# A change to a kernel

A Trainium2 kernel in Tile. Each change is traced through the code before it is run; then its result is given, and at the end why.

## The inputs

From the reference program:

~~~python
D_MODEL = 1024
BATCH = 1
SEQ = 2048
DEPTH = 1
D_PLE = 256
GRID_W = 64
D_SSM = 512
SSM_GROUP = 16
N_SSM_GROUPS = D_SSM // SSM_GROUP
SSM_STATE = 64
DT_MIN = 1e-3
DT_MAX = 1e-1
D_NA = 512
NA_HEADS = 8
NA_HEAD_DIM = D_NA // NA_HEADS
NA_ROWS_MAX = 8
NA_COLS = 16
D_MIX = D_SSM + D_NA
D_IN_PROJ = 2 * D_SSM + 4 * D_NA
EPS = 1e-6
kernel_name = "hybrid_s5_natten_sandwich_ple_encoder"
_drawn_inputs = setup_inputs
def setup_inputs(seed: int = 0) -> dict:
    key = jax.random.key(seed)
    ks = jax.random.split(key, 24)
    f32 = jnp.float32
    G, P, H = N_SSM_GROUPS, SSM_STATE, SSM_GROUP
    nrm = lambda kk, shape, s: jax.random.normal(kk, shape, f32) * s
    n_idx = jnp.arange(P, dtype=f32)
    return {
        "x": nrm(ks[0], (BATCH, SEQ, D_MODEL), 1.0),
        "p": nrm(ks[1], (DEPTH, BATCH, SEQ, D_PLE), 1.0),
        "norm_pre": 1.0 + nrm(ks[2], (DEPTH, D_MODEL), 0.02),
        "norm_post": 1.0 + nrm(ks[3], (DEPTH, D_MODEL), 0.02),
        "w_in": nrm(ks[4], (DEPTH, D_MODEL, D_IN_PROJ), D_MODEL ** -0.5),
        "ssm_a_re": -0.5 + nrm(ks[5], (DEPTH, 2, G, P), 0.01),
        "ssm_a_im": math.pi * n_idx + nrm(ks[6], (DEPTH, 2, G, P), 0.01),
        "ssm_log_dt": jax.random.uniform(ks[7], (DEPTH, 2, G), f32,
                                         minval=math.log(DT_MIN), maxval=math.log(DT_MAX)),
        "ssm_b_re": nrm(ks[8], (DEPTH, 2, G, P, H), H ** -0.5),
        "ssm_b_im": nrm(ks[9], (DEPTH, 2, G, P, H), H ** -0.5),
        "ssm_c_re": nrm(ks[10], (DEPTH, 2, G, H, P), P ** -0.5),
        "ssm_c_im": nrm(ks[11], (DEPTH, 2, G, H, P), P ** -0.5),
        "ssm_d": nrm(ks[12], (DEPTH, G, H), 1.0),
        "w_glu": nrm(ks[13], (DEPTH, D_SSM, D_SSM), D_SSM ** -0.5),
        "b_glu": nrm(ks[14], (DEPTH, D_SSM), 0.01),
        "na_rpb": nrm(ks[15], (DEPTH, NA_HEADS, 2 * NA_ROWS_MAX - 1, 2 * NA_COLS - 1), 0.02),
        "w_out": nrm(ks[16], (DEPTH, D_MIX, D_MODEL), D_MIX ** -0.5),
        "w_ple": nrm(ks[17], (DEPTH, D_PLE, D_MODEL), D_PLE ** -0.5),
        "ple_norm": 1.0 + nrm(ks[18], (DEPTH, D_MODEL), 0.02),
        "w_ple_gate": nrm(ks[19], (DEPTH, D_MODEL, D_MODEL), D_MODEL ** -0.5),
    }
def setup_inputs(seed=0):
    import zlib
    import numpy as np
    out = dict(_drawn_inputs(seed))
    spreads = {}
    factors = {'norm_post': 15.007,
     'ssm_a_re': 200.0,
     'b_glu': 8.0,
     'na_rpb': 8.0,
     'ple_norm': 110.069,
     'ssm_b_re': 2.847,
     'ssm_b_im': 2.842,
     'ssm_c_re': 2.823,
     'ssm_c_im': 2.821}
    for name, (base, spread) in spreads.items():
        noise = np.random.default_rng([zlib.crc32(name.encode()), seed]).standard_normal(out[name].shape)
        drawn = base * np.exp(spread * noise) if base else spread * noise
        out[name] = __import__('jax').numpy.asarray(drawn.astype(out[name].dtype))
    for name, factor in factors.items():
        out[name] = (out[name] * factor).astype(out[name].dtype)
    return out
~~~

## The kernel

This version passes the check below. Parts that the changes do not touch are left out, as marked.

~~~python
import itertools
import math
from contextlib import ExitStack
import numpy as np
import concourse.bass as bass
import concourse.tile as tile
from concourse import mybir
F32 = mybir.dt.float32
F32R = mybir.dt.float32r
I32 = mybir.dt.int32
AF = mybir.ActivationFunctionType
ALU = mybir.AluOpType
PSUM = bass.MemoryType.PSUM
DRAM = bass.MemoryType.DRAM
S = 2048
DM = 1024
KT = DM // 128
G = 32
H = 16
T = 8
FAC = T + 1
OUT = T + 2
CHP = 2 * T + 3
NTAB = CHP + 12
NCH = S // T
GB = 2
NB = G // GB
GD = 2 * GB
EPS = 1e-6
RATE = (10.3, 12.3)
STEPS = 64
AHEAD = 12
REACH = 1
LAG_TURN, LAG_WEIGH = 2, 3
BIG = 1e30
SWAP = [(i + 16) % 32 for i in range(32)]
MAGIC = 12582912.0
TWO_PI = 2.0 * math.pi
def ap_of(t, offset, dims):
    return bass.AP(t.tensor, t.offset + offset, dims)
class Layer:
    def __init__(self, ctx, tc, a):
        self.ctx, self.tc, self.nc, self.a = ctx, tc, tc.nc, a
    def rsqrt_small(self, pool, v, shape, tag):
        nc = self.nc
        r = pool.tile(shape, F32, tag=tag + "r", name=tag + "r")
        t = pool.tile(shape, F32, tag=tag + "t", name=tag + "t")
        i = pool.tile(shape, I32, tag=tag + "i", name=tag + "i")
        nc.vector.tensor_scalar(i, v.bitcast(I32), 1, None, ALU.arith_shift_right)
        nc.vector.tensor_scalar(r.bitcast(I32), i, -1, 0x5F3759DF, ALU.mult, ALU.add)
        for _ in range(3):
            nc.vector.tensor_mul(t, r, r)
            nc.vector.scalar_tensor_tensor(t, t, -0.5, v, ALU.mult, ALU.mult)
            nc.vector.scalar_tensor_tensor(r, t, 1.5, r, ALU.add, ALU.mult)
        return r
    def slot(self, tag, n, shape=(128, 4096), dt=F32):
        return self.xp.tile(list(shape), dt, tag=tag, name=n, bufs={"A": 5, "B": 2, "C": 1}[tag])
    class Ring:
        def __init__(self, slot, off, shape, n):
            self.size = math.prod(shape)
            self.views = [self.shaped(slot[:, off + i * self.size : off + (i + 1) * self.size], shape) for i in range(n)]
            self.at = -1
        @staticmethod
        def shaped(v, shape):
            names = "abcd"[: len(shape)]
            return v.rearrange(f"p ({' '.join(names)}) -> p {' '.join(names)}", **dict(zip(names, shape)))
        def __add__(self, other):
            self.views = self.views + other.views
            return self
        def __call__(self):
            self.at = (self.at + 1) % len(self.views)
            return self.views[self.at]
    def setup(self):
        nc, tc, a, ctx = self.nc, self.tc, self.a, self.ctx
        self.const = ctx.enter_context(tc.tile_pool(name="const", bufs=1))
        self.dram = ctx.enter_context(tc.tile_pool(name="dram", bufs=1, space=DRAM))
        c = self.const
        self.ps = ctx.enter_context(tc.tile_pool(name="ps", bufs=1, space=PSUM))
        self.xp = ctx.enter_context(tc.tile_pool(name="xp", bufs=1))
        self.rp = ctx.enter_context(tc.tile_pool(name="rp", bufs=1))
        self.nbank = -1
        self.ident = c.tile([128, 128], F32, name="ident")
        self.gpre = c.tile([128, KT], F32, name="gpre")
        d = self.dram
        self.u_scr = [d.tile([128, T, NCH], F32, name=f"u_scr{m}") for m in range(4)]
        self.y_scr = [d.tile([4, 128, T, 64], F32, name=f"y_scr{b}") for b in range(4)]
        self.q_scr = [d.tile([128, S], F32, name=f"q_scr{m}") for m in range(4)]
        self.kk_scr = [d.tile([128, S], F32, name=f"kk_scr{m}") for m in range(4)]
        self.v_scr = [d.tile([4, 4, 128, 128], F32, name=f"v_scr{m}") for m in range(4)]
        self.zn_scr = [d.tile([128, 4, 512], F32, name=f"zn_scr{b}") for b in range(4)]
        self.zs_scr = [d.tile([128, 4, 512], F32, name=f"zs_scr{b}") for b in range(4)]
        self.k_scr = [d.tile([H, GB, 240], F32, name=f"k_scr{n}") for n in range(NB)]
        self.tab_scr = d.tile([128, NB, NTAB, 2, GD], F32, name="tab_scr")
        self.ys_scr = [d.tile([128, 4, 512], F32, name=f"ys_scr{b}") for b in range(4)]
        self.yn_scr = [d.tile([128, 4, 512], F32, name=f"yn_scr{b}") for b in range(4)]
        self.o_scr = [d.tile([128, DM], F32, name=f"o_scr{t}") for t in range(16)]
    def load_x(self, b):
        nc, a = self.nc, self.a
        th, tl = ("AA", "AA", "AB", "BC")[b]
        self.xh.append(self.slot(th, f"xh{b}", (128, KT, 512), F32R))
        self.xl.append(self.slot(tl, f"xl{b}", (128, KT, 512), F32R))
        xl, xh = self.xl[b], self.xh[b]
        xt = a["xT"].rearrange("(k p) t -> p k t", p=128)
        for kp in range(KT // 2):
            sl = slice(2 * kp, 2 * kp + 2)
            xr = self.xs.tile([128, 2, 512], F32, tag="xr", name="xr", bufs=3)
            nc.sync.dma_start(xr, xt[:, sl, 512 * b : 512 * b + 512])
            for e in range(2):
                k = 2 * kp + e
                g = self.gpre[:, k : k + 1]
                nc.scalar.activation(xh[:, k, :], xr[:, e, :], AF.Copy, scale=g)
                nc.vector.scalar_tensor_tensor(xl[:, k, :], xr[:, e, :], g, xh.bitcast(F32)[:, k, :], ALU.mult, ALU.subtract)
            yield
    def row_scale(self, b):
        nc = self.nc
        var = self.xs.tile([128, 4], F32, tag="var", name="var", bufs=2)
        for i in range(4):
            t = 512 * b + 128 * i
            xn = self.xs.tile([128, DM], F32, tag="xn", name="xn", bufs=2)
            nc.sync.dma_start(xn, self.a["x"][t : t + 128, :])
            nc.scalar.activation(xn, xn, AF.Square, accum_out=var[:, i : i + 1])
        nc.vector.tensor_scalar(var, var, 1.0 / DM, EPS, ALU.mult, ALU.add)
        r = self.rsqrt_small(self.xs, var, [128, 4], "rx")
        pb = self.ps2("pt")
        for i in range(4):
            nc.tensor.matmul(
                pb[:, 128 * i : 128 * i + 128], r[:, i : i + 1].to_broadcast([128, 128]), self.ident, start=True, stop=True
            )
        nc.scalar.copy(self.rbc[:, 512 * b : 512 * b + 512], pb)
    def w_tiles(self, pool):
        return [pool.tile([128, KT, 128], F32R, tag=t, name=t) for t in ("wh", "wl")]
    def load_half(self, w, col, half, mul=1.0):
        nc = self.nc
        wh, wl = w
        sl = slice(4 * half, 4 * half + 4)
        wr = self.rp.tile([128, 4, 128], F32, tag="raw", name="wr", bufs=2)
        nc.sync.dma_start(wr, self.a["w_in"].rearrange("(k p) c -> p k c", p=128)[:, sl, col : col + 128])
        nc.scalar.mul(wh[:, sl], wr, mul)
        nc.vector.scalar_tensor_tensor(wl[:, sl], wr, mul, wh.bitcast(F32)[:, sl], ALU.mult, ALU.subtract)
    def load_w(self, col, pool=None, mul=1.0):
        w = self.w_tiles(pool or self.wp)
        for half in range(2):
            self.load_half(w, col, half, mul)
        return w
    def dense(self, *args, **kw):
        return self.run_steps(self.dense_steps(*args, **kw))
    @staticmethod
    def run_steps(steps):
        while True:
            try:
                next(steps)
            except StopIteration as e:
                return e.value
    def dense_steps(self, w, b, banks=4, tag=None):
        nc = self.nc
        wh, wl = w
        ps = self.bank(banks) if tag is None else self.tagged(tag)
        n = 0
        for k in range(KT):
            for st, mv in ((wh, self.xh[b]), (wh, self.xl[b]), (wl, self.xh[b])):
                nc.tensor.matmul(ps, st[:, k, :], mv[:, k, :], start=n == 0, stop=n == 3 * KT - 1)
                n += 1
                yield
        return ps
    def bank(self, n=3):
        self.nbank = (self.nbank + 1) % n
        return self.tagged(("pm", "pm", "pm", "pv")[self.nbank])
    def tagged(self, t):
        return self.ps.tile([128, 512], F32, tag=t, name="pd", bufs={"pm": 3, "pv": 1}.get(t, 2))
    def ps2(self, tag):
        return self.ps.tile([128, 512], F32, tag=tag, name="p_" + tag, bufs=2)
    def project(self, col, evac):
        w = self.load_w(col, mul=0.125 if 1024 <= col < 1536 else 1.0)
        for b in range(4):
            evac(b, self.dense(w, b), self.rbc[:, 512 * b : 512 * b + 512])
    def start(self):
        nc, a = self.nc, self.a
        w = [self.w_tiles(self.xs if m == 2 else self.wp) for m in range(3)]
        x = self.load_x(0)
        for half in range(2):
            for m in range(3):
# ... lines 182 to 184 left out
                if m != 1:
                    next(x, None)
        nc.sync.dma_start(self.ident, a["ident"])
        self.ssm_tables()
        for b in range(4):
            if b:
                self.run_steps(self.load_x(b))
            self.row_scale(b)
            ps = [self.dense(w[m], b, tag=("pv", "qk", "qk")[m] if b % 2 else "pm") for m in range(3)]
            for m in range(3):
                self.ev_u(m)(b, ps[m], self.rbc[:, 512 * b : 512 * b + 512])
    def ev_u(self, m):
        def f(b, ps, rb):
            nc = self.nc
            t = self.ev.tile([128, T, 64], F32, tag="ev", name="ev_u")
            nc.vector.tensor_mul(
                t[:, ::-1, :], ps.rearrange("p (c t) -> p t c", t=T), rb.rearrange("p (c t) -> p t c", t=T)
            )
            nc.sync.dma_start(self.u_scr[m][:, :, 64 * b : 64 * b + 64], t)
        return f
    def ev_z(self, scr, m, mul):
        def f(b, ps, rb):
            nc = self.nc
            t = self.ev.tile([128, 512], F32, tag="ev", name="ev_z")
            nc.vector.scalar_tensor_tensor(t, ps, mul, rb, ALU.mult, ALU.mult)
            th = self.ev.tile([128, 512], F32, tag="ev", name="ev_th")
            nc.scalar.activation(th, t, AF.Tanh, scale=0.5 / mul)
            nc.vector.scalar_tensor_tensor(t, th, 1.0, t, ALU.add, ALU.mult)
            nc.sync.dma_start(scr[b][:, m], t)
        return f
    def ev_q(self, m):
        def f(b, ps, rb):
            nc = self.nc
            t = self.ev.tile([128, 512], F32, tag="ev", name="ev_q")
            v = lambda z: z.rearrange("p (r j c) -> p j r c", j=4, c=16)
            nc.vector.tensor_mul(t.rearrange("p (j r c) -> p j r c", j=4, c=16), v(ps), v(rb))
            nc.sync.dma_start(self.q_scr[m][:, 512 * b : 512 * b + 512], t)
        return f
    def rotated(self, t, ps, rb):
        nc = self.nc
        v = lambda x: x.rearrange("p (r c) -> p r c", c=64)
        nc.vector.tensor_mul(v(t)[:, :, 0:56], v(ps)[:, :, 8:64], v(rb)[:, :, 8:64])
        nc.vector.tensor_mul(v(t)[:, :, 56:64], v(ps)[:, :, 0:8], v(rb)[:, :, 0:8])
    def rot_rows(self, b):
        for lo in (0, 4):
            row = (8 * b + lo - 4) % 32
            yield slice(64 * lo, 64 * lo + 256), slice(64 * row, 64 * row + 256)
    def ev_k(self, m):
        def f(b, ps, rb):
            nc = self.nc
            t = self.ev.tile([128, 512], F32, tag="ev", name="ev_k")
            self.rotated(t, ps, rb)
            for s, d in self.rot_rows(b):
                nc.sync.dma_start(self.kk_scr[m][:, d], t[:, s])
        return f
    def ev_v(self, m):
        def f(b, ps, rb):
            nc = self.nc
            t = self.ev.tile([128, 4, 8, 16], F32, tag="ev", name="ev_v")
            n3 = lambda x: x[:, 0:512].rearrange("p (r c) -> p r c", c=64)[:, :, 8:56].rearrange("p r (j c) -> p j r c", c=16)
            w3 = lambda x: ap_of(x, 56, [list(x.ap[0]), [64, 8], [-56, 2], [1, 8]])
            nc.vector.tensor_mul(t[:, 0:3], n3(ps), n3(rb))
            nc.vector.tensor_mul(t[:, 3].rearrange("p r (h c) -> p r h c", h=2), w3(ps), w3(rb))
# ... lines 248 to 250 left out
            vt = self.ev.tile([128, 4, 128], F32, tag="ev", name="ev_vt")
# ... lines 252 to 254 left out
            nc.sync.dma_start(v[b, 0:64], vt[64:128])
        return f
    def ssm_tables(self):
        nc, a = self.nc, self.a
        E, V = nc.gpsimd, nc.vector
        N = 2 * G
        p, c = self.gt, self.st
        def new(tag):
            return p.tile([128, N], F32, tag=tag, name=tag)
        ar, ai, ld = new("ar"), new("ai"), new("ld")
        nc.sync.dma_start(ar, a["a_re"])
        nc.sync.dma_start(ai, a["a_im"])
        nc.sync.dma_start(ld, ap_of(a["log_dt"], 0, [[0, 128], [1, N]]))
        sgn = c.tile([128, 1], F32, name="sgn")
        nc.sync.dma_start(sgn, a["sgn"])
        nsgn = c.tile([128, 1], F32, name="nsgn")
        E.tensor_scalar(nsgn, sgn, -1.0, 1.0, ALU.mult, ALU.mult)
        hpi = c.tile([128, 1], F32, name="hpi")
        E.memset(hpi, math.pi / 2)
        dt, mag, phi, k, t1, t2 = new("dt"), new("mag"), new("phi"), new("kk"), new("t1"), new("t2")
        nc.scalar.activation(dt, ld, AF.Exp)
        E.tensor_mul(t1, dt, ar)
        nc.scalar.activation(mag, t1, AF.Exp)
        E.tensor_mul(phi, dt, ai)
        E.tensor_scalar(k, phi, 1.0 / TWO_PI, MAGIC, ALU.mult, ALU.add)
        E.tensor_scalar(k, k, MAGIC, 1.0, ALU.subtract, ALU.mult)
        c1 = 6.28125
        c2 = float((np.float32(TWO_PI - c1).view(np.int32) & np.int32(-4096)).view(np.float32))
        c3 = float(np.float32(TWO_PI - c1 - c2))
        for cc in (c1, c2, c3):
            E.tensor_scalar(t1, k, -cc, 1.0, ALU.mult, ALU.mult)
            E.tensor_add(phi, phi, t1)
        lim = float(np.float32(3.1415925))
        V.tensor_scalar(phi, phi, lim, -lim, ALU.min, ALU.max)
        sin, cos, ab = new("sin"), new("cos"), new("ab")
        nc.scalar.activation(sin, phi, AF.Sin)
        V.tensor_scalar(ab, phi, -1.0, None, ALU.mult)
        V.tensor_max(ab, ab, phi)
        nc.scalar.activation(cos, ab, AF.Sin, scale=-1.0, bias=hpi)
        tab = self.slot("C", "tab")[:, : NB * NTAB * 2 * GD].rearrange("p (n k r g) -> p n k r g", n=NB, k=NTAB, r=2)
        w = lambda t: t.rearrange("p (n g) -> p n g", n=NB)
        ent = lambda k0, n, ri: tab[:, :, k0 : k0 + n, ri, :]
        one = lambda k0, ri: tab[:, :, k0, ri, :]
        rpt = lambda k0, n, ri: ap_of(tab, (k0 * 2 + ri) * GD, [list(tab.ap[0]), [NTAB * 2 * GD, NB], [0, n], [1, GD]])
        E.memset(one(0, 0), 1.0)
        E.memset(one(0, 1), 0.0)
        E.tensor_mul(one(1, 0), w(mag), w(cos))
        E.tensor_mul(one(1, 1), w(mag), w(sin))
        nre, den = new("nre"), new("den")
        E.tensor_scalar(w(nre), one(1, 0), -1.0, 1.0, ALU.add, ALU.mult)
        E.tensor_mul(den, ar, ar)
        E.tensor_mul(t1, ai, ai)
        E.tensor_add(den, den, t1)
        V.reciprocal(den, den)
        E.tensor_mul(t1, nre, ar)
        E.tensor_mul(w(t2), one(1, 1), w(ai))
        E.tensor_add(t1, t1, t2)
        E.tensor_mul(one(FAC, 0), w(t1), w(den))
        E.tensor_mul(w(t1), one(1, 1), w(ar))
        E.tensor_mul(t2, nre, ai)
        E.tensor_sub(t1, t1, t2)
        E.tensor_mul(t1, t1, den)
        E.tensor_scalar(one(FAC, 1), w(t1), sgn, 1.0, ALU.mult, ALU.mult)
        def cmul(src, by, dst, n):
            t = [p.tile([128, NB, 4, GD], F32, tag=f"cm{i}", name=f"cm{i}")[:, :, 0:n, :] for i in range(4)]
            for o, x, y in zip(t, (0, 1, 0, 1), (0, 1, 1, 0)):
                E.tensor_mul(o, ent(src, n, x), rpt(by, n, y))
            E.tensor_sub(ent(dst, n, 0), t[0], t[1])
            E.tensor_add(ent(dst, n, 1), t[2], t[3])
        for n in (1, 2, 4):
            cmul(1, n, n + 1, n)
        for ri in range(2):
            E.tensor_scalar(one(CHP, ri), one(T, ri), 1.0, 1.0, ALU.mult, ALU.mult)
        for n in (1, 2, 4):
            cmul(CHP, CHP + n - 1, CHP + n, n)
        for n in range(4):
            cmul(CHP + 7 + n, CHP + 7 + n, CHP + 8 + n, 1)
        for k0, n in ((0, 4), (4, 5)):
            E.tensor_scalar(ent(OUT + k0, n, 0), ent(k0, n, 0), nsgn, 1.0, ALU.mult, ALU.mult)
            E.tensor_scalar(ent(OUT + k0, n, 1), ent(k0, n, 1), -1.0, 1.0, ALU.mult, ALU.mult)
        for k0, n in ((0, T + 1), (CHP, 12)):
            E.tensor_scalar(ent(k0, n, 1), ent(k0, n, 1), sgn, 1.0, ALU.mult, ALU.mult)
        nc.sync.dma_start(self.tab_scr, tab)
        self.dcol = c.tile([H, G], F32, name="dcol")
        nc.sync.dma_start(self.dcol, a["ssm_d"])
    def ssm_gen(self, n):
        nc, a, w = self.nc, self.a, self.sw
        E = nc.gpsimd
        tab = w.tile([128, CHP, 2, GD], F32, tag="tab", name="tab", bufs=1)
        nc.sync.dma_start(tab, self.tab_scr[:, n, 0:CHP])
        chp = w.tile([128, NTAB - CHP, 2, GD], F32, tag="chp", name="chp", bufs=2)
        nc.sync.dma_start(chp, self.tab_scr[:, n, CHP:])
        raw = w.tile([128, 4, GD, H], F32, tag="raw", name="raw", bufs=1)
        nc.sync.dma_start(raw, a["bc"][:, n])
        sh = [128, GD, H]
        y1 = w.tile(sh, F32, tag="y1", name="y1", bufs=1)
        y2 = w.tile(sh, F32, tag="y2", name="y2", bufs=1)
        bc = lambda ri: tab[:, FAC, ri, :].unsqueeze(2).to_broadcast(sh)
        E.tensor_mul(y1, raw[:, 0], bc(0))
        E.tensor_mul(y2, raw[:, 1], bc(1))
        E.tensor_add(y1, y1, y2)
        nc.vector.stream_shuffle(y2, y1, SWAP)
        et = w.tile([128, GD, T, H], F32, tag="et", name="et", bufs=1)
        gt = w.tile([128, GD, T + 1, H], F32, tag="gt", name="gt", bufs=2)
        tmp = w.tile([128, GB, T + 1, H], F32, tag="gtmp", name="gtmp", bufs=1)
        def gen(out, x1, x2, d, k0, step, cnt):
            sel = slice(GB * d, GB * d + GB)
            sh4 = [128, GB, cnt, H]
            co = lambda ri: ap_of(tab, k0 * 2 * GD + ri * GD + GB * d,
                                  [list(tab.ap[0]), [1, GB], [step * 2 * GD, cnt], [0, H]])
            o = out[:, sel, 0:cnt, :]
            b4 = lambda x: x[:, sel, :].unsqueeze(2).to_broadcast(sh4)
            t = tmp[:, :, 0:cnt, :]
            E.tensor_mul(o, b4(x1), co(0))
            E.tensor_mul(t, b4(x2), co(1))
            E.tensor_add(o, o, t)
        gen(et, y1, y2, 0, 0, 1, T)
        gen(et, y1, y2, 1, T - 1, -1, T)
        gen(gt, raw[:, 2], raw[:, 3], 0, OUT, 1, T + 1)
        gen(gt, raw[:, 2], raw[:, 3], 1, OUT + T, -1, T + 1)
        pw = self.ps2("qk")
        for i in range(GD):
            nc.tensor.transpose(pw[:, 128 * i : 128 * i + 128], et[:, i].rearrange("p t h -> p (t h)"), self.ident)
        win = w.tile([128, GD, 128], F32, tag="win", name="win", bufs=2)
        nc.scalar.copy(win, pw.rearrange("p (g s) -> p g s", g=GD))
        pk = self.ps2("qk")
        kal = w.tile([H, GB, 240], F32, tag="kal", name="kal", bufs=1)
        for g in range(GB):
            pg = pk[0:H, 240 * g : 240 * g + 240]
            nc.tensor.matmul(pg[:, 0:128], y1[:, GB + g, :], gt[:, GB + g, 1:, :].rearrange("p t h -> p (t h)"),
                             start=g == 0, stop=False, skip_group_check=True)
            nc.tensor.matmul(pg[:, 112:240], y1[:, g, :], gt[:, g, :T, :].rearrange("p t h -> p (t h)"),
                             start=False, stop=g == GB - 1, skip_group_check=True)
        nc.scalar.copy(kal, pk[0:H, 0 : 240 * GB].rearrange("p (g x) -> p g x", g=GB))
        for g in range(GB):
            col = GB * n + g
            nc.vector.scalar_tensor_tensor(kal[:, g, 112:128], self.ident[0:H, 0:H], self.dcol[:, col : col + 1],
                                           kal[:, g, 112:128], ALU.mult, ALU.add)
        m = w.tile([128, GB, 128], F32, tag="m", name="m", bufs=2)
        nc.sync.dma_start(self.k_scr[n], kal)
        nc.sync.dma_start(m, ap_of(self.k_scr[n], 0, [[16, T], [GB * 240, H], [240, GB], [1, 128]]))
        return chp, win, gt, m
    def ssm_batch(self, n, chp, win, gt, m):
        nc, w = self.nc, self.sw
        V = nc.vector
        LB, NBK = 8, NCH // 8
        u = w.tile([128, GB, NCH], F32, tag="u", name="u", bufs=2)
        for g in range(GB):
            gg = GB * n + g
            nc.sync.dma_start(u[:, g, :], self.u_scr[gg // 8][16 * (gg % 8) : 16 * (gg % 8) + 16].rearrange("h t c -> t h c"))
        x = w.tile([128, GD, NCH + 1], F32, tag="x", name="x", bufs=2)
        nc.gpsimd.memset(x[:, :, 0:1], 0.0)
        rev = lambda t, base: ap_of(t, base + NCH - 1, [list(t.ap[0]), [-1, NCH]])
        for d in range(2):
            pv = self.ps2("pt")
            for g in range(GB):
                mv = u[:, g, :] if d == 0 else rev(u, g * NCH)
                nc.tensor.matmul(pv[:, NCH * g : NCH * g + NCH], win[:, GB * d + g, :], mv, start=True, stop=True)
            nc.scalar.copy(x[:, GB * d : GB * d + GB, 1:], pv.rearrange("p (g c) -> p g c", g=GB))
        xb = x[:, :, 1:].rearrange("p g (b j) -> p g b j", j=LB)
        sh = [128, GD, NBK]
        def axpy(src, dst, idx, nb):
            s2 = [128, GD, nb]
            sw = w.tile(sh, F32, tag="sw", name="sw", bufs=2)[:, :, 0:nb]
            t1 = w.tile(sh, F32, tag="t1", name="t1", bufs=2)[:, :, 0:nb]
            t2 = w.tile(sh, F32, tag="t2", name="t2", bufs=2)[:, :, 0:nb]
            V.stream_shuffle(sw, src, SWAP)
            V.tensor_mul(t1, src, chp[:, idx, 0, :].unsqueeze(2).to_broadcast(s2))
            V.tensor_mul(t2, sw, chp[:, idx, 1, :].unsqueeze(2).to_broadcast(s2))
            V.tensor_add(t1, t1, t2)
            V.tensor_add(dst, dst, t1)
        for j in range(1, LB):
            axpy(xb[:, :, :, j - 1], xb[:, :, :, j], 0, NBK)
        car = w.tile(sh, F32, tag="car", name="car", bufs=1)
        V.tensor_copy(car, xb[:, :, :, LB - 1])
        for k in range(5):
            dd = 1 << k
            axpy(car[:, :, 0 : NBK - dd], car[:, :, dd:], 7 + k, NBK - dd)
        scar = w.tile(sh, F32, tag="scar", name="scar", bufs=1)
        V.stream_shuffle(scar, car, SWAP)
        for gi in range(GD):
            ta = w.tile([128, NBK - 1, LB], F32, tag="ta", name="ta", bufs=2)
            tb = w.tile([128, NBK - 1, LB], F32, tag="tb", name="tb", bufs=1)
            for o, cc, ri in ((ta, car, 0), (tb, scar, 1)):
                nc.gpsimd.tensor_mul(
                    o,
                    cc[:, gi, 0 : NBK - 1].unsqueeze(2).to_broadcast([128, NBK - 1, LB]),
                    ap_of(chp, ri * GD + gi, [list(chp.ap[0]), [0, NBK - 1], [2 * GD, LB]]),
                )
            nc.gpsimd.tensor_add(ta, ta, tb)
            V.tensor_add(xb[:, gi, 1:, :], xb[:, gi, 1:, :], ta)
        py = self.ps2("qk")
        for g in range(GB):
            o = py[:, NCH * g : NCH * g + NCH]
            nc.tensor.matmul(o, m[:, g, :], u[:, g, :], start=True, stop=False)
            nc.tensor.matmul(o, gt[:, g, 1:, :].rearrange("p t h -> p (t h)"), x[:, g, 0:NCH], start=False, stop=False)
            nc.tensor.matmul(o, gt[:, GB + g, :T, :].rearrange("p t h -> p (t h)"), rev(x, (GB + g) * (NCH + 1)),
                             start=False, stop=True)
        y = w.tile([128, GB, NCH], F32, tag="y", name="y", bufs=1)
# ... lines 454 to 461 left out
    def phase1(self):
        tc, nc = self.tc, self.nc
        self.es1 = es = ExitStack()
        P = lambda name, bufs, **kw: es.enter_context(tc.tile_pool(name=name, bufs=bufs, **kw))
        self.st = P("st", 1)
        self.rbc = self.st.tile([128, S], F32, name="rbc")
        self.wp = P("wp", 2)
        self.ev = P("ev", 3)
        with tc.tile_pool(name="xs", bufs=1) as self.xs, tc.tile_pool(name="gt", bufs=1) as self.gt:
            self.xh, self.xl = [], []
            self.start()
        jobs = [(384, self.ev_u(3))]
        for c, ev in ((1024, self.ev_q), (1536, self.ev_k), (2048, self.ev_v)):
            jobs += [(c + 128 * m, ev(m)) for m in range(4)]
        jobs += [(2560 + 128 * m, self.ev_z(self.zn_scr, m, 0.5)) for m in range(4)]
        jobs.append((512, self.ev_z(self.zs_scr, 0, 0.25)))
        with tc.tile_pool(name="sw", bufs=1) as self.sw:
            for n in range(len(jobs)):
                if n < NB:
                    self.ssm_batch(n, *self.ssm_gen(n))
                self.project(*jobs[n])
        self.rt = self.ctx.enter_context(tc.tile_pool(name="rt", bufs=1, side="right"))
        tail = P("tail", 1)
        ws = [self.load_w(512 + 128 * m, tail if m == 3 else None) for m in range(1, 4)]
        self.tail = [(w, self.ev_z(self.zs_scr, m + 1, 0.25)) for m, w in enumerate(ws)]
        for b in range(2):
            for _ in self.zs(b):
                pass
    def zs(self, b):
        for w, ev in self.tail:
            ps = yield from self.dense_steps(w, b, 3)
            ev(b, ps, self.rbc[:, 512 * b : 512 * b + 512])
    def glu_weights(self):
        nc, a = self.nc, self.a
        w = self.slot("B", "glu_w").bitcast(F32R)
        self.wgh, self.wgl = (w[:, o : o + 2048].rearrange("p (k c) -> p k c", k=4) for o in (0, 2048))
        for k in range(4):
            wr = self.rp.tile([128, 512], F32, tag="raw", name="raw", bufs=2)
# ... lines 500 to 502 left out
        bg = self.const.tile([128, 4], F32, name="bg")
        nc.sync.dma_start(bg, a["b_glu"])
        self.bgh = self.const.tile([128, 4], F32, name="bgh")
        nc.vector.tensor_scalar(self.bgh, bg, 0.5, None, ALU.mult)
    def glu_buffers(self):
        x = self.slot("A", "glu_x")
        self.g_set = [x[:, o : o + 1024].rearrange("p (k c) -> p k c", k=4) for o in (0, 1024, 2048)]
    def glu(self, b):
        nc, p = self.nc, self.mp
        zs = [p.tile([128, 2, 512], F32, tag="o", name="zs", bufs=2) for _ in range(2)]
        for e in range(2):
            nc.sync.dma_start(zs[e], self.zs_scr[b][:, 2 * e : 2 * e + 2])
        for t in (0, 4):
            if t:
                g = p.tile([128, 4, 256], F32, tag="y", name="g", bufs=2)
                gh, gl = (p.tile([128, 4, 256], F32R, tag=n, name="g" + n, bufs=2) for n in ("yh", "yl"))
            else:
                g, gh, gl = self.g_set
                gh, gl = gh.bitcast(F32R), gl.bitcast(F32R)
# ... lines 522 to 525 left out
            for e in range(2):
                ge = g[:, 2 * e : 2 * e + 2].rearrange("p m (t c) -> p m t c", t=4)
                nc.gpsimd.tensor_mul(v[e], v[e], ge)
            for m in range(4):
                ps = self.bank()[:, 0:256]
# ... lines 531 to 537 left out
                th = p.tile([128, 256], F32, tag="th", name="th", bufs=4)
                nc.scalar.activation(th, ps, AF.Tanh, scale=0.5, bias=self.bgh[:, m : m + 1])
                vm = v[m // 2][:, m % 2]
                nc.vector.scalar_tensor_tensor(vm, th.rearrange("p (t c) -> p t c", t=4), 1.0, vm, ALU.add, ALU.mult)
        for e in range(2):
            nc.sync.dma_start(self.ys_scr[b][:, 2 * e : 2 * e + 2], zs[e])
    def na_buffers(self):
        R = self.Ring
        s1, s2, s3, s4 = (self.slot("A", f"na{n}") for n in range(4))
        s5 = self.rt.tile([128, 4096], F32, tag="P", name="na4", bufs=1)
        s6 = self.rt.tile([128, 4096], F32, tag="D", name="na5", bufs=1)
        self.b_bm = R(s1, 0, (2, 3, 512), 1) + R(s2, 0, (2, 3, 512), 1)
        self.b_q, self.b_y = R(s1, 3072, (512,), 2), R(s2, 3072, (512,), 2)
        self.b_k, self.b_v = R(s3, 0, (1024,), 2), R(s3, 2048, (8, 128), 2)
        self.b_s, self.b_zn = R(s4, 0, (512,), 6), R(s4, 3072, (512,), 2)
        self.b_pt = R(s5, 0, (2048,), 2) + R(s6, 0, (2048,), 2)
    def na_units(self):
        nc, a = self.nc, self.a
        unit = 0
        for blocks in ((1, 2), (3, 0)):
            for hp in range(4):
                kind = None
                for n, i in enumerate(blocks):
                    it = (0, 1, 1, 2)[i]
# ... lines 562 to 574 left out
                    def done(po, zn=zn, hp=hp, i=i, n=n):
                        y = self.b_y()
                        t4 = lambda x: x.rearrange("p (r j c) -> p j r c", j=4, c=16)
                        nc.vector.tensor_mul(t4(y), po.rearrange("p (j r c) -> p j r c", j=4, c=16), t4(zn))
                        nc.sync.dma_start(self.yn_scr[i][:, hp], y)
                        self.attended += n
                    yield js, q, k, v, bm, done
    def scores(self, j, q, k, bm):
# ... lines 583 to 590 left out
        for par in range(2):
            s = self.b_s()
            mn, sm, rs = (c.tile([128, 1], F32, tag=t, name=t, bufs=8) for t in ("mn", "sm", "rs"))
# ... lines 594 to 600 left out
    def turn(self, j, ss, pts):
        nc = self.nc
        for s, pT in zip(ss, pts):
            pt = self.ps2("pt")
            for n in range(4):
                mm = nc.tensor.transpose(pt[:, 128 * n : 128 * n + 128], s[:, 128 * n : 128 * n + 128], self.ident)
            base, step = ((j - 1) * 512 + 128, 512 if j == 3 else 384) if j else (0, 1536)
            nc.scalar.copy(ap_of(pT, base, [list(pT.ap[0]), [step, 2], [256, 2], [1, 128]]),
                           pt.rearrange("p (j i q) -> p j i q", j=2, i=2))
        self.turned.append(mm)
    def weigh(self, po, jk, v, pts, first, last):
        for rb in range(2):
            for par in range(2):
                own = slice(64 * par, 64 * par + 64)
                pw = po[own]
                o = ap_of(pw, 128 * jk % 384, [list(pw.ap[0]), [384 if jk == 3 else 128, 2], [1, 128]])
                c = 512 * jk + 256 * rb
                self.nc.tensor.matmul(o, v[:, 4 * rb + jk, own], pts[par][:, c : c + 256],
                                      start=first and rb == 0, stop=last and rb == 1, skip_group_check=True)
    def attention(self, fill):
        units = self.na_units()
        st = {}
        for t in range(STEPS + LAG_WEIGH):
# ... lines 624 to 630 left out
            if t >= LAG_WEIGH:
                n = (t - LAG_WEIGH) % 4
                (_, _, _, v, _, done), j, _, pp = st.pop(t - LAG_WEIGH)
                if n == 0:
                    po = self.ps.tile([128, 512], F32, tag="pv", name="po", bufs=1)
# ... lines 636 to 645 left out
    def split_rows(self, src, k, h, l):
        nc = self.nc
        for e in range(2):
            sl = slice(512 * e, 512 * e + 512)
            r = self.rp.tile([128, 512], F32, tag="raw", name="raw", bufs=2)
            nc.sync.dma_start(r, src[128 * k : 128 * k + 128, sl])
            nc.scalar.copy(h[:, sl], r)
            nc.vector.tensor_sub(l[:, sl], r, h.bitcast(F32)[:, sl])
    def out_weights(self, src, slots):
        hs, ls = [], []
        for k2, t in enumerate(slots):
            t = t.bitcast(F32R)
            for e in range(2):
                h, l = (t[:, DM * n : DM * n + DM] for n in (2 * e, 2 * e + 1))
                self.split_rows(src, 2 * k2 + e, h, l)
                hs.append(h)
                ls.append(l)
        return hs, ls
    def mm_tok(self, ps, xh, xl, wh, wl, halves=((0, 1),)):
        nc = self.nc
        nk = len(wh)
        for es, k in itertools.product(halves, range(nk)):
            for n, (st, mv) in enumerate(((xh, wh), (xh, wl), (xl, wh))):
                for e in es:
                    nc.tensor.matmul(ps[e], st[:, k, :], mv[k][:, 512 * e : 512 * e + 512],
                                     start=k == 0 and n == 0, stop=k == nk - 1 and n == 2)
                    yield
    def rstd_rows(self, srcs, junk, tag, mul=None):
# ... lines 674 to 676 left out
        ss = p.tile([128, n], F32, tag=tag + "ss", name=tag + "ss", bufs=2)
        for e, src in enumerate(srcs):
            nc.scalar.activation(junk[:, w * e : w * e + w], src, AF.Square, accum_out=ss[:, e : e + 1])
        var = p.tile([128, 1], F32, tag=tag + "var", name=tag + "var", bufs=2)
# ... lines 681 to 687 left out
    def mix_tile(self, t, banks):
        nc, a, p = self.nc, self.a, self.mp
        i, c = t // 4, 128 * (t % 4)
        y = p.tile([128, KT, 128], F32, tag="y", name="y", bufs=2)
        for n, scr in enumerate((self.ys_scr[i], self.yn_scr[i])):
            nc.sync.dma_start(y[:, 4 * n : 4 * n + 4], scr[:, :, c : c + 128])
        yh = p.tile([128, KT, 128], F32R, tag="yh", name="yh", bufs=2)
        yl = p.tile([128, KT, 128], F32R, tag="yl", name="yl", bufs=2)
# ... lines 696 to 699 left out
        o = p.tile([128, DM], F32, tag="o", name="o", bufs=2)
# ... lines 701 to 703 left out
    def beside(self, order):
# ... lines 705 to 710 left out
        self.mp = self.ctx.enter_context(tc.tile_pool(name="mp", bufs=1, reuse_waits="tile"))
        for b in (1, 2, 3, 0):
            yield from self.glu(b)
        self.npost = self.mp.tile([128, DM], F32, name="npost")
# ... lines 715 to 721 left out
    def phase23(self):
        tc, nc, a = self.tc, self.nc, self.a
        R = self.Ring
# ... lines 725 to 728 left out
        def fill(t):
            due[0] += RATE[0 if t < STEPS // 2 else 1] / 3
            while due[0] >= 1:
                due[0] -= 1
                after = self.scored[max(t - REACH, 0)] if t < STEPS else self.turned[min(t - LAG_TURN - 1, STEPS - 1)]
                with tc.issue_after(after.ins):
                    next(beside, None)
# ... lines 736 to 742 left out
        pw = self.out_weights(a["w_ple"], [self.rt.tile([128, 4096], F32, tag="P", name="wp", bufs=1)])
        for t in order[8:]:
            self.run_steps(self.mix_tile(t, 4))
        s0 = self.rt.tile([128, 4096], F32, tag="D", name="p3", bufs=1)
# ... lines 747 to 757 left out
    def ple_in(self, t):
# ... lines 759 to 761 left out
        xt = p.tile([128, DM], F32, tag="y", name="xt", bufs=2)
        nc.sync.dma_start(h1, self.o_scr[t])
        pr = self.e_pr()
        ph, pl = (p.tile([128, 2, 128], F32R, tag="th", name=n, bufs=4) for n in ("ph", "pl"))
# ... lines 766 to 768 left out
        hh, hl = (p.tile([128, KT, 128], F32R, tag=n, name=n, bufs=2) for n in ("yh", "yl"))
# ... lines 770 to 804 left out
    def run(self):
        self.setup()
        self.phase1()
        self.phase23()
IN_ORDER = ["x", "xT", "pT", "gpre", "npost", "plen", "w_in", "w_glu", "b_glu", "w_out", "w_ple", "w_gate",
# ... lines 810 to 828 left out
    def gdo(v):
        v = v.reshape(2, NB, GB, *v.shape[2:])
        return np.swapaxes(v, 0, 1).reshape(2 * G, *v.shape[3:])
# ... lines 832 to 847 left out
def kernel(**inputs):
# ... lines 849 to 853 left out
    for k in IN_ORDER:
        a[k] = nc.dram_tensor(f"in_{k}_dram", arrays[k].shape, mybir.dt.from_np(arrays[k].dtype), kind="ExternalInput").ap()
    a["out"] = nc.dram_tensor("out_0_dram", (S, DM), F32, kind="ExternalOutput").ap()
# ... lines 857 to 861 left out
~~~

## The check

Each version is built for the chip and then run in the instruction-level simulator with its race detector on. The run must end, and the outputs must be finite and agree with the reference within bounds. A version can fail by a data race, a semaphore race, a deadlock, NaN or inf, wrong values, a read of memory that it has not written, or a refusal by the build. The simulator fills memory that was never written with NaN and refuses most reads of bytes that still belong to an earlier tile. Tile gives a tile its slot at its first write; tiles of one tag take their slots in the order in which the code first writes them, while other ready work may be reordered; a deadlock over slots is found when the kernel is built. The race detector takes semaphore waits and drains, with what follows from them, as order. Queue order serves between TensorE's matmuls and transposes, except in the row-tile case below; on another engine it does not order a compute instruction's write after an earlier compute instruction's read, whatever the distance. It also counts as data races, when nothing orders them, two engines on one PSUM bank and 32-partition quadrant, reads included; two matmuls from different row tiles of one tiling mode into one bank and quadrant; and two Pool instructions in which different Q7 cores both read or both write the same 16 partitions, the cores being counted from each operand's start partition. A wait on an engine's compute instruction covers its earlier compute instructions. Most reads of SBUF or PSUM bytes last written under another tensor's name are refused, padding included.

## Change 1, to the kernel above

~~~diff
--- before.py
+++ after.py
@@ -19,10 +19,11 @@
 H = 16
 T = 8
 FAC = T + 1
-OUT = T + 2
-CHP = 2 * T + 3
-NTAB = CHP + 12
+NTAB = T + 2
 NCH = S // T
+NPR = NCH // 2
+FINE, COARSE = 16, NPR // 16
+NROT = FINE + COARSE + 1
 GB = 2
 NB = G // GB
 GD = 2 * GB
@@ -91,6 +92,7 @@
         self.zs_scr = [d.tile([128, 4, 512], F32, name=f"zs_scr{b}") for b in range(4)]
         self.k_scr = [d.tile([H, GB, 240], F32, name=f"k_scr{n}") for n in range(NB)]
         self.tab_scr = d.tile([128, NB, NTAB, 2, GD], F32, name="tab_scr")
+        self.rot_scr = d.tile([128, NB, 2, GD, NROT], F32, name="rot_scr")
         self.ys_scr = [d.tile([128, 4, 512], F32, name=f"ys_scr{b}") for b in range(4)]
         self.yn_scr = [d.tile([128, 4, 512], F32, name=f"yn_scr{b}") for b in range(4)]
         self.o_scr = [d.tile([128, DM], F32, name=f"o_scr{t}") for t in range(16)]
@@ -275,6 +277,9 @@
         nc.scalar.activation(dt, ld, AF.Exp)
         E.tensor_mul(t1, dt, ar)
         nc.scalar.activation(mag, t1, AF.Exp)
+        rot = self.slot("C", "rot")[:, : NB * 2 * GD * NROT].rearrange("p (n r g k) -> p n r g k", n=NB, r=2, g=GD)
+        w = lambda t: t.rearrange("p (n g) -> p n g", n=NB)
+        nc.scalar.activation(rot[:, :, 0, :, NROT - 1], w(t1), AF.Exp, scale=2.0 * T)
         E.tensor_mul(phi, dt, ai)
         E.tensor_scalar(k, phi, 1.0 / TWO_PI, MAGIC, ALU.mult, ALU.add)
         E.tensor_scalar(k, k, MAGIC, 1.0, ALU.subtract, ALU.mult)
@@ -291,8 +296,7 @@
         V.tensor_scalar(ab, phi, -1.0, None, ALU.mult)
         V.tensor_max(ab, ab, phi)
         nc.scalar.activation(cos, ab, AF.Sin, scale=-1.0, bias=hpi)
-        tab = self.slot("C", "tab")[:, : NB * NTAB * 2 * GD].rearrange("p (n k r g) -> p n k r g", n=NB, k=NTAB, r=2)
-        w = lambda t: t.rearrange("p (n g) -> p n g", n=NB)
+        tab = p.tile([128, NB, NTAB, 2, GD], F32, tag="tab", name="tab")
         ent = lambda k0, n, ri: tab[:, :, k0 : k0 + n, ri, :]
         one = lambda k0, ri: tab[:, :, k0, ri, :]
         rpt = lambda k0, n, ri: ap_of(tab, (k0 * 2 + ri) * GD, [list(tab.ap[0]), [NTAB * 2 * GD, NB], [0, n], [1, GD]])
@@ -315,35 +319,46 @@
         E.tensor_sub(t1, t1, t2)
         E.tensor_mul(t1, t1, den)
         E.tensor_scalar(one(FAC, 1), w(t1), sgn, 1.0, ALU.mult, ALU.mult)
-        def cmul(src, by, dst, n):
+        def cmul(src, by, dst, n, ent, rpt):
             t = [p.tile([128, NB, 4, GD], F32, tag=f"cm{i}", name=f"cm{i}")[:, :, 0:n, :] for i in range(4)]
             for o, x, y in zip(t, (0, 1, 0, 1), (0, 1, 1, 0)):
                 E.tensor_mul(o, ent(src, n, x), rpt(by, n, y))
             E.tensor_sub(ent(dst, n, 0), t[0], t[1])
             E.tensor_add(ent(dst, n, 1), t[2], t[3])
         for n in (1, 2, 4):
-            cmul(1, n, n + 1, n)
-        for ri in range(2):
-            E.tensor_scalar(one(CHP, ri), one(T, ri), 1.0, 1.0, ALU.mult, ALU.mult)
+            cmul(1, n, n + 1, n, ent, rpt)
+        E.tensor_scalar(ent(0, T + 1, 1), ent(0, T + 1, 1), sgn, 1.0, ALU.mult, ALU.mult)
+        nc.sync.dma_start(self.tab_scr, tab)
+        rent = lambda k0, n, ri: rot[:, :, ri, :, k0 : k0 + n].rearrange("p n g k -> p n k g")
+        rrpt = lambda k0, n, ri: ap_of(rot, ri * GD * NROT + k0,
+                                       [list(rot.ap[0]), [2 * GD * NROT, NB], [0, n], [NROT, GD]])
+        for k in (0, FINE):
+            E.memset(rot[:, :, 0, :, k], 1.0)
+            E.memset(rot[:, :, 1, :, k], 0.0)
+        E.memset(rot[:, :, 1, :, NROT - 1], 0.0)
+        for ri, x in enumerate((cos, sin)):
+            E.tensor_scalar(rot[:, :, ri, :, 1], w(x), 1.0, 1.0, ALU.mult, ALU.mult)
+        for n in range(4):
+            cmul(1, 1, 1, 1, rent, rrpt)
         for n in (1, 2, 4):
-            cmul(CHP, CHP + n - 1, CHP + n, n)
-        for n in range(4):
-            cmul(CHP + 7 + n, CHP + 7 + n, CHP + 8 + n, 1)
-        for k0, n in ((0, 4), (4, 5)):
-            E.tensor_scalar(ent(OUT + k0, n, 0), ent(k0, n, 0), nsgn, 1.0, ALU.mult, ALU.mult)
-            E.tensor_scalar(ent(OUT + k0, n, 1), ent(k0, n, 1), -1.0, 1.0, ALU.mult, ALU.mult)
-        for k0, n in ((0, T + 1), (CHP, 12)):
-            E.tensor_scalar(ent(k0, n, 1), ent(k0, n, 1), sgn, 1.0, ALU.mult, ALU.mult)
-        nc.sync.dma_start(self.tab_scr, tab)
+            cmul(1, n, n + 1, n, rent, rrpt)
+        cmul(1, 8, 9, 4, rent, rrpt)
+        cmul(5, 8, 13, 3, rent, rrpt)
+        cmul(8, 8, FINE + 1, 1, rent, rrpt)
+        for n in (1, 2, 4):
+            cmul(FINE + 1, FINE + n, FINE + n + 1, min(n, COARSE - 1 - n), rent, rrpt)
+        E.tensor_scalar(rot[:, :, 1, :, :], rot[:, :, 1, :, :], sgn, 1.0, ALU.mult, ALU.mult)
+        nc.sync.dma_start(self.rot_scr, rot)
+        self.nsgn = nsgn
         self.dcol = c.tile([H, G], F32, name="dcol")
         nc.sync.dma_start(self.dcol, a["ssm_d"])
     def ssm_gen(self, n):
         nc, a, w = self.nc, self.a, self.sw
         E = nc.gpsimd
-        tab = w.tile([128, CHP, 2, GD], F32, tag="tab", name="tab", bufs=1)
-        nc.sync.dma_start(tab, self.tab_scr[:, n, 0:CHP])
-        chp = w.tile([128, NTAB - CHP, 2, GD], F32, tag="chp", name="chp", bufs=2)
-        nc.sync.dma_start(chp, self.tab_scr[:, n, CHP:])
+        tab = w.tile([128, NTAB, 2, GD], F32, tag="tab", name="tab", bufs=2)
+        nc.sync.dma_start(tab, self.tab_scr[:, n])
+        rt = w.tile([128, 2, GD, NROT], F32, tag="rt", name="rt", bufs=2)
+        nc.sync.dma_start(rt, self.rot_scr[:, n])
         raw = w.tile([128, 4, GD, H], F32, tag="raw", name="raw", bufs=1)
         nc.sync.dma_start(raw, a["bc"][:, n])
         sh = [128, GD, H]
@@ -354,6 +369,7 @@
         E.tensor_mul(y2, raw[:, 1], bc(1))
         E.tensor_add(y1, y1, y2)
         nc.vector.stream_shuffle(y2, y1, SWAP)
+        E.tensor_scalar(raw[:, 2:4], raw[:, 2:4], self.nsgn, 1.0, ALU.mult, ALU.mult)
         et = w.tile([128, GD, T, H], F32, tag="et", name="et", bufs=1)
         gt = w.tile([128, GD, T + 1, H], F32, tag="gt", name="gt", bufs=2)
         tmp = w.tile([128, GB, T + 1, H], F32, tag="gtmp", name="gtmp", bufs=1)
@@ -370,15 +386,25 @@
             E.tensor_add(o, o, t)
         gen(et, y1, y2, 0, 0, 1, T)
         gen(et, y1, y2, 1, T - 1, -1, T)
-        gen(gt, raw[:, 2], raw[:, 3], 0, OUT, 1, T + 1)
-        gen(gt, raw[:, 2], raw[:, 3], 1, OUT + T, -1, T + 1)
+        gen(gt, raw[:, 2], raw[:, 3], 0, 0, 1, T + 1)
+        gen(gt, raw[:, 2], raw[:, 3], 1, T, -1, T + 1)
+        ru = w.tile([128, 2, GD, COARSE, FINE], F32, tag="ru", name="ru", bufs=2)
+        rt2 = w.tile([128, GD, COARSE, FINE], F32, tag="gtmp", name="rt2", bufs=1)
+        fine = lambda ri: rt[:, ri, :, 0:FINE].unsqueeze(2).to_broadcast([128, GD, COARSE, FINE])
+        coarse = lambda ri: rt[:, ri, :, FINE : FINE + COARSE].unsqueeze(3).to_broadcast([128, GD, COARSE, FINE])
+        E.tensor_mul(ru[:, 0], coarse(0), fine(0))
+        E.tensor_mul(rt2, coarse(1), fine(1))
+        E.tensor_sub(ru[:, 0], ru[:, 0], rt2)
+        E.tensor_mul(ru[:, 1], coarse(0), fine(1))
+        E.tensor_mul(rt2, coarse(1), fine(0))
+        E.tensor_add(ru[:, 1], ru[:, 1], rt2)
         pw = self.ps2("qk")
         for i in range(GD):
             nc.tensor.transpose(pw[:, 128 * i : 128 * i + 128], et[:, i].rearrange("p t h -> p (t h)"), self.ident)
         win = w.tile([128, GD, 128], F32, tag="win", name="win", bufs=2)
         nc.scalar.copy(win, pw.rearrange("p (g s) -> p g s", g=GD))
         pk = self.ps2("qk")
-        kal = w.tile([H, GB, 240], F32, tag="kal", name="kal", bufs=1)
+        kal = self.ev.tile([H, GB, 240], F32, tag="ev", name="kal")
         for g in range(GB):
             pg = pk[0:H, 240 * g : 240 * g + 240]
             nc.tensor.matmul(pg[:, 0:128], y1[:, GB + g, :], gt[:, GB + g, 1:, :].rearrange("p t h -> p (t h)"),
@@ -393,11 +419,10 @@
         m = w.tile([128, GB, 128], F32, tag="m", name="m", bufs=2)
         nc.sync.dma_start(self.k_scr[n], kal)
         nc.sync.dma_start(m, ap_of(self.k_scr[n], 0, [[16, T], [GB * 240, H], [240, GB], [1, 128]]))
-        return chp, win, gt, m
-    def ssm_batch(self, n, chp, win, gt, m):
+        return tab, rt, ru, win, gt, m
+    def ssm_batch(self, n, tab, rt, ru, win, gt, m):
         nc, w = self.nc, self.sw
         V = nc.vector
-        LB, NBK = 8, NCH // 8
         u = w.tile([128, GB, NCH], F32, tag="u", name="u", bufs=2)
         for g in range(GB):
             gg = GB * n + g
@@ -411,38 +436,25 @@
                 mv = u[:, g, :] if d == 0 else rev(u, g * NCH)
                 nc.tensor.matmul(pv[:, NCH * g : NCH * g + NCH], win[:, GB * d + g, :], mv, start=True, stop=True)
             nc.scalar.copy(x[:, GB * d : GB * d + GB, 1:], pv.rearrange("p (g c) -> p g c", g=GB))
-        xb = x[:, :, 1:].rearrange("p g (b j) -> p g b j", j=LB)
-        sh = [128, GD, NBK]
-        def axpy(src, dst, idx, nb):
-            s2 = [128, GD, nb]
-            sw = w.tile(sh, F32, tag="sw", name="sw", bufs=2)[:, :, 0:nb]
-            t1 = w.tile(sh, F32, tag="t1", name="t1", bufs=2)[:, :, 0:nb]
-            t2 = w.tile(sh, F32, tag="t2", name="t2", bufs=2)[:, :, 0:nb]
+        xe = x[:, :, 1:].rearrange("p g (k e) -> p e g k", e=2)
+        one, two = xe[:, 0], xe[:, 1]
+        f3 = lambda z: z.rearrange("p g a b -> p g (a b)")
+        new = lambda tag: w.tile([128, GD, NPR], F32, tag=tag, name=tag, bufs=1)
+        def times(src, re, im, op, n=NPR, out=None):
+            sw, t = new("sw")[:, :, 0:n], new("t")[:, :, 0:n] if out is None else out
             V.stream_shuffle(sw, src, SWAP)
-            V.tensor_mul(t1, src, chp[:, idx, 0, :].unsqueeze(2).to_broadcast(s2))
-            V.tensor_mul(t2, sw, chp[:, idx, 1, :].unsqueeze(2).to_broadcast(s2))
-            V.tensor_add(t1, t1, t2)
-            V.tensor_add(dst, dst, t1)
-        for j in range(1, LB):
-            axpy(xb[:, :, :, j - 1], xb[:, :, :, j], 0, NBK)
-        car = w.tile(sh, F32, tag="car", name="car", bufs=1)
-        V.tensor_copy(car, xb[:, :, :, LB - 1])
-        for k in range(5):
-            dd = 1 << k
-            axpy(car[:, :, 0 : NBK - dd], car[:, :, dd:], 7 + k, NBK - dd)
-        scar = w.tile(sh, F32, tag="scar", name="scar", bufs=1)
-        V.stream_shuffle(scar, car, SWAP)
-        for gi in range(GD):
-            ta = w.tile([128, NBK - 1, LB], F32, tag="ta", name="ta", bufs=2)
-            tb = w.tile([128, NBK - 1, LB], F32, tag="tb", name="tb", bufs=1)
-            for o, cc, ri in ((ta, car, 0), (tb, scar, 1)):
-                nc.gpsimd.tensor_mul(
-                    o,
-                    cc[:, gi, 0 : NBK - 1].unsqueeze(2).to_broadcast([128, NBK - 1, LB]),
-                    ap_of(chp, ri * GD + gi, [list(chp.ap[0]), [0, NBK - 1], [2 * GD, LB]]),
-                )
-            nc.gpsimd.tensor_add(ta, ta, tb)
-            V.tensor_add(xb[:, gi, 1:, :], xb[:, gi, 1:, :], ta)
+            V.tensor_mul(t, src, re)
+            V.tensor_mul(sw, sw, im)
+            V.tensor_tensor(t, t, sw, op)
+            return t
+        step = lambda ri, n: tab[:, T, ri, :].unsqueeze(2).to_broadcast([128, GD, n])
+        V.tensor_add(two, two, times(one, step(0, NPR), step(1, NPR), ALU.add))
+        v = times(two, f3(ru[:, 0]), f3(ru[:, 1]), ALU.subtract)
+        for i in range(GD):
+            V.tensor_tensor_scan(v[:, i], rt[:, 0, i, NROT - 1 : NROT].to_broadcast([128, NPR]), v[:, i], 0.0, ALU.mult, ALU.add)
+        times(v, f3(ru[:, 0]), f3(ru[:, 1]), ALU.add, out=two)
+        nx = NPR - 1
+        V.tensor_add(one[:, :, 1:], one[:, :, 1:], times(two[:, :, 0:nx], step(0, nx), step(1, nx), ALU.add, nx))
         py = self.ps2("qk")
         for g in range(GB):
             o = py[:, NCH * g : NCH * g + NCH]
~~~

### Trace

1. The diff, hunk by hunk.
 - Constants: NTAB=10, FAC=9, NCH=256, NPR=128, FINE=16, COARSE=8, NROT=25; OUT and CHP go.
 - setup: DRAM `rot_scr` [128,16,2,4,25].
 - ssm_tables: `rot` takes slot "C"; an Exp with scale 16; `tab` moves to pool gt.
 - Table building: `cmul` takes `ent`/`rpt`; rotation powers are built; OUT entries are dropped; `self.nsgn` is kept.
 - ssm_gen: `tab` and `rt` are loaded with bufs=2; `raw[:, 2:4]` is scaled; `ru` is new; `rt2` shares tag "gtmp"; `kal` moves to tag "ev".
 - ssm_batch: blocked scan replaced by pair sums, rotation, `tensor_tensor_scan`, rotation back, and an update of `one`.

2. Does `rot` fit its slot, and is the slot free? 16·2·4·25 = 3200 of 4096 floats. Tag "C" has bufs=1, and its next user is `xl3` through "BC"[1], loaded in `start` after `ssm_tables`. Nothing in `ssm_tables` waits on xl3, so there is no cycle. The slot's first use is the Exp write.

3. Is every byte of `rot` written before `nc.sync.dma_start(self.rot_scr, rot)`? Index 24 real is the Exp, imaginary is a memset. Indices 0 and 16 are memsets in both parts. Index 1 gets cos/sin and four squarings, giving power 16 = 2T. n=1 writes 2; n=2 writes 3,4; n=4 writes 5..8. `cmul(1, 8, 9, 4...)` writes 9..12, and `cmul(5, 8, 13, 3...)` writes 13..15. `cmul(8, 8, FINE + 1, 1...)` writes 17. The last loop: n=1, min(1,6)=1 writes 18; n=2, min(2,5)=2 writes 19,20; n=4, min(4,3)=3 writes 21..23. All 25 are covered, and each source precedes its use.

4. Are the powers right? Index 17 = 8+8 = 16 units. 18 is 17·17 = 32 units. 19,20 are (1,2)+2 = 3,4 coarse steps. 21..23 are (1,2,3)+4 = 5,6,7. `rrpt` strides 200, 0, 25 match the layout 2·GD·NROT and NROT. In-place squaring reads its source into cm0..cm3 before writing, so it is sound.

5. `tab`: indices 0..8 are filled, and FAC both parts, before its DMA. `ent(0, T + 1, 1)` gets sgn, and FAC's imaginary part already had it. Nothing is left unwritten in 10 entries.

6. Do the dropped OUT entries change signs? Formerly gt = raw2·re·nsgn − raw3·im. Now raw2 and raw3 carry nsgn, and im carries sgn: raw3·nsgn·sgn·im = −raw3·im, given sgn = ±1. The ranges 0..8 and 8..0 reproduce the old ones. `nsgn` lives in `st`, open through phase1. `raw` is scaled before the gt `gen` calls, and y1 uses only raw[0:2].

7. Space during `start`, bytes per partition: xp 8·16384 = 131072; rp 4096; st 8416; wp 16384; ev 6144; const 1376. Base 167488. xs: xr 12288, xn 8192, wh/wl 8192, small ones 160: 28832. gt: 14·256 + 4096 + 5120 = 12800. Total 209120 against about 208 KiB. It fits on the printed tiles.

8. Space with `sw`: tab 640, rt 1600, raw 1024, y1/y2 512, et 2048, gt 4608, gtmp 2048, ru 8192, win 4096, m 2048, u 4096, x 8256 (4112 padded to 4128), sw and t 4096, y 2048. Sum 45312. With the base, 212800, leaving next to nothing. The tail of `ssm_batch` is left out and might hold another tile. The same sum for the old version is 40256, so growth is 5056. The printed lines do not exceed the limit, but this is narrow.

9. Can `kal` under "ev" stall? It is 1920 bytes in 2048-byte slots, with three slots. It is written by the scalar copy, updated on Vector, stored by DMA, then released; the next evacuation tiles come after it in code. `kal` finishes without needing a later one; in `ev_z`, `t` needs the later `th`, and the three slots hold both. The DMA reads 16 partitions × 480, all written.

10. "gtmp": `tmp` serves four `gen` calls, then `rt2` is first written. Its uses end before the next batch's `tmp`. Both are Pool users in order. All Pool operands start at partition 0, so each core keeps its own 16 partitions.

11. Tags "sw" and "t", bufs=1. Does a live tile get overwritten? The conditional in `times` binds only to the second tuple item. Call 1: t#1 is consumed by the `tensor_add` into `two`. Call 2: t#2 is `v`. Call 3 has `out=two`, so it takes only sw#3, and `v` stays alive. Call 4 takes t#4 after v's last read in call 3. No tile is needed after its successor's first write, so there is no slot cycle.

12. Shapes: `xe` splits x[:, :, 1:] into k=128, e=2. `one`, `two` are [128,4,128], step 2. `f3(ru[:, 0])` merges 8×16 to 128, with k = 16a+b matching coarse·fine. The final call has n=127 on two[0:127] against one[1:128]. The bounds hold.

13. Mathematics: `two` becomes x[2k+1] + A8·x[2k]. Multiplying by conj(u^k), with `ALU.subtract` on the swapped term, unwinds the phase. The scan with r = mag^16 gives v[k] = r·v[k−1] + v[k]. Multiplying by u^k restores S[k] = A16·S[k−1] + pair. Then one[k] += A8·S[k−1] uses an unmodified `one`. This equals the old recurrence.

14. Is `tensor_tensor_scan` legal? Out and second input are identical [128,128] SBUF views; the first is a stride-0 broadcast of rt[...,24]. All start at partition 0, so the two-quadrant hazard the Trainium skill gives in its VectorE page does not arise. Argument order (mult, then add, initial 0.0) suits r·state + v. It has two tensor streams and fp32.

15. Numbers: ar ≈ −100 and dt between 1e-3 and 0.1 give r from e^-1.6 down to e^-160, which flushes to 0, finite. Since conj(u^k) stands for the inverse, a modulus error enters squared. Power 2032 at about 1e-7 per step gives roughly 4e-4 for the last chunks, on the inter-chunk part only. Phase error cancels between the two turns except over short lags, since r decays fast. This is a modest error, though the check's bound is not printed.

16. Removed Pool updates ta/tb carried Tile's own dependencies only. The new chain reads x after the scalar copies and before the matmuls, on the same tile, so Tile adds the waits. `ru`, `rt` and `tab` have two buffers. PSUM use is unchanged.

17. Weighing: no certain fault appears. The riskiest places are the narrow spare space and the in-place scan; `out=two` and the separate `v` close the slot question, and moving `kal` to "ev" keeps the printed total inside the limit. Rounding from the rotation comes next. The forecast is that the version passes.

Verdict before the run: it passes the check (chance of passing: 79 in 100).

### Result

The version passed the check. It also gave the right result on a Trainium2 chip.

## Why change 1 passed

A near version read memory that it had not written, or went out of bounds:

~~~text
RuntimeError: Attempt to read data for sbuf tensor rot_236 (id: 39) accessed memory that's partially uninitialized
~~~

From that version to this one:

~~~diff
--- before.py
+++ after.py
@@ -336,4 +336,5 @@
             E.memset(rot[:, :, 0, :, k], 1.0)
             E.memset(rot[:, :, 1, :, k], 0.0)
+        E.memset(rot[:, :, 1, :, NROT - 1], 0.0)
         for ri, x in enumerate((cos, sin)):
             E.tensor_scalar(rot[:, :, ri, :, 1], w(x), 1.0, 1.0, ALU.mult, ALU.mult)
~~~

The sharpest place is the spare column `NROT - 1` = 24 of `rot`. Its real part is written by `nc.scalar.activation(rot[:, :, 0, :, NROT - 1], w(t1), AF.Exp, scale=2.0 * T)`. No `cmul` reaches column 24: they end at 15, 17 and 23. The imaginary part has one writer before the sign step, `E.memset(rot[:, :, 1, :, NROT - 1], 0.0)`. After it, `E.tensor_scalar(rot[:, :, 1, :, :], rot[:, :, 1, :, :], sgn, ...)` reads all 25 columns, and the DMA to `rot_scr` copies them.

The near version lacks only that memset, and its message names `rot_236` as partially uninitialized. The message names no instruction; the sign step is likely the reader, being the first to touch that column's imaginary part.

The deciding rule is the checker's: most reads of memory never written are refused, this one among them. The printed batch code uses only `rt[:, 0, i, NROT - 1 : NROT]`, the real part, so the missing value would have entered no printed result; its effect on a chip was not run.

The remaining columns are complete. Column 1 is copied from `cos` and `sin` and squared four times, 0 and 16 are memsets, and the products fill 2 to 15 and 17 to 23. The scan then uses r = exp(16·t1) on states turned by conj(u^k), and the second turn restores them. The chip run gave the right result.

The trace in hindsight. The forecast was right. Step 3 decided it: it counts the writers of all 25 columns, "index 24 real is the Exp, imaginary is a memset", exactly the bytes the near version left unwritten. The recount gives 209120 bytes in `start` and 212800 with `sw`, barely inside the limit of about 208 KiB. Step 8 left open a tile in the hidden tail of `ssm_batch`; the build settles that it fits. Step 15 rested on an estimated rounding error and an unprinted bound, and step 6 on `sgn` being ±1; the pass shows the values stay within the check. Step 17 ranks space and the scan as riskiest and does not name the memset.

To carry over. When a table gains a spare column of which only one half is used, list the writers of both halves before any operation or DMA that sweeps the whole table, because the checker refuses the unwritten half even if no result uses it.
